# A change to a kernel

A Trainium2 kernel in raw Bass. Each change is traced through the code before it is run; then its result is given, and at the end why.

## The inputs

From the reference program:

~~~python
D_MODEL = 2048
BATCH = 1
SEQ = 256
DEPTH = 2
EPS = 1e-6
N_EVEN = (DEPTH + 1) // 2
N_ODD = DEPTH // 2
D_A = D_MODEL // 2
POOL_WINDOWS = (2, 4, 8, 16)
N_POOL_GROUPS = len(POOL_WINDOWS)
G_A = D_A // N_POOL_GROUPS
D_B = D_MODEL // 2
H_B = 4
DH_B = D_B // H_B
CHUNK = 128
D_IN_AB = D_A + 2 * D_B
D_MIX_AB = D_A + D_B
D_C = D_MODEL
CONV_K = 31
D_FF = ((8 * D_MODEL // 3 + 255) // 256) * 256
kernel_name = "hybrid_pool_sgu_conformer_block"
_drawn_inputs = setup_inputs
def setup_inputs(seed: int = 0) -> dict:
    key = jax.random.key(seed)
    ks = jax.random.split(key, 32)
    f32 = jnp.float32
    nrm = lambda k, shape, scale: (jax.random.normal(k, shape, f32) * scale).astype(f32)
    gain = lambda k, shape: 1.0 + 0.05 * jax.random.normal(k, shape, f32)
    bias = lambda k, shape: 0.02 * jax.random.normal(k, shape, f32)
    NE, NO, L = N_EVEN, N_ODD, DEPTH
    return {
        "x": jax.random.normal(ks[0], (BATCH, SEQ, D_MODEL), f32),
        "ab_norm_pre": gain(ks[1], (NE, D_MODEL)),
        "ab_w_in": nrm(ks[2], (NE, D_MODEL, D_IN_AB), D_MODEL ** -0.5),
        "a_w_group": nrm(ks[3], (NE, N_POOL_GROUPS, G_A, G_A), G_A ** -0.5),
        "a_scale": 0.5 + 0.1 * jax.random.normal(ks[4], (NE, D_A), f32),
        "b_ln_g": gain(ks[5], (NE, D_B)),
        "b_ln_b": bias(ks[6], (NE, D_B)),
        "b_w_s": nrm(ks[7], (NE, H_B, CHUNK, CHUNK), CHUNK ** -0.5),
        "b_b_s": gain(ks[8], (NE, H_B, CHUNK)),
        "ab_w_out": nrm(ks[9], (NE, D_MIX_AB, D_MODEL), D_MIX_AB ** -0.5),
        "ab_norm_post": gain(ks[10], (NE, D_MODEL)),
        "c_norm_pre": gain(ks[11], (NO, D_MODEL)),
        "c_w_pw1": nrm(ks[12], (NO, D_MODEL, 2 * D_C), D_MODEL ** -0.5),
        "c_b_pw1": bias(ks[13], (NO, 2 * D_C)),
        "c_w_dw": nrm(ks[14], (NO, CONV_K, D_C), CONV_K ** -0.5),
        "c_b_dw": bias(ks[15], (NO, D_C)),
        "c_ln_g": gain(ks[16], (NO, D_C)),
        "c_ln_b": bias(ks[17], (NO, D_C)),
        "c_w_pw2": nrm(ks[18], (NO, D_C, D_MODEL), D_C ** -0.5),
        "c_b_pw2": bias(ks[19], (NO, D_MODEL)),
        "c_norm_post": gain(ks[20], (NO, D_MODEL)),
        "f_norm_pre": gain(ks[21], (L, D_MODEL)),
        "f_w_gate": nrm(ks[22], (L, D_MODEL, D_FF), D_MODEL ** -0.5),
        "f_w_up": nrm(ks[23], (L, D_MODEL, D_FF), D_MODEL ** -0.5),
        "f_w_down": nrm(ks[24], (L, D_FF, D_MODEL), D_FF ** -0.5),
        "f_norm_post": gain(ks[25], (L, D_MODEL)),
    }
def setup_inputs(seed=0):
    import zlib
    import numpy as np
    out = dict(_drawn_inputs(seed))
    spreads = {}
    factors = {'b_ln_b': 5.994, 'c_b_pw1': 4.765, 'c_ln_b': 5.033, 'c_b_pw2': 3.196}
    for name, (base, spread) in spreads.items():
        noise = np.random.default_rng([zlib.crc32(name.encode()), seed]).standard_normal(out[name].shape)
        drawn = base * np.exp(spread * noise) if base else spread * noise
        out[name] = __import__('jax').numpy.asarray(drawn.astype(out[name].dtype))
    for name, factor in factors.items():
        out[name] = (out[name] * factor).astype(out[name].dtype)
    return out
~~~

## The kernel

This version passes the check below. Parts that the changes do not touch are left out, as marked.

~~~python
from contextlib import ExitStack
import concourse.bass as bass
import numpy as np
from concourse import mybir
F32 = mybir.dt.float32
F32R = mybir.dt.float32r
ALU = mybir.AluOpType
ACT = mybir.ActivationFunctionType
AX = mybir.AxisListType
P = 128
D = 2048
SEQ = 256
T = SEQ // P
KT = D // P
# ... lines 15 to 22 left out
UNIT = 1024
BANK = 512
# ... lines 25 to 27 left out
Q_V = 0
Q_CONST = 4
Q_A = 5
Q_U = 9
# ... lines 32 to 44 left out
V_ASCALE = 64
V_BA, V_BG, V_BDW, V_LNG, V_LNB = 72, 88, 104, 120, 136
# ... lines 47 to 49 left out
def used_count(q, s):
    before_consts = isinstance(q, int) and q < Q_CONST
    return (q if before_consts else q - 1) * 4 + (s + 1)
def lo_count(q, s, after_pool=False):
# ... lines 54 to 57 left out
def x_square(b, t, c):
    if b == 0:
        return 4 * t + c
    return 8 + 16 * (b - 1) + (6 * (t + 1) + c if b == 2 else 8 + 4 * t + c)
def by_tile_halves(t, c):
    return 4 * (c // 2) + 2 * t + c % 2
# ... lines 64 to 69 stand in the diff
def trunk(nc, d_x, d_units, d_vecs, d_taps, d_ident, d_bs, d_lng, d_lnb, d_bpw2, d_post, d_out):
    with ExitStack() as ctx:
        sb = lambda name, shape, dt=F32: ctx.enter_context(nc.sbuf_tensor(name, shape, dt))
        sem = lambda name: ctx.enter_context(nc.semaphore(name))
        x = sb("x", [P, T, D])
        xT_hi = sb("xT_hi", [P, KT, SEQ], F32R)
        xT_lo = sb("xT_lo", [P, KT, SEQ], F32R)
        raw = sb("raw", [P, 4, UNIT])
        w_hi = sb("w_hi", [P, 4, UNIT], F32R)
# ... lines 79 to 88 stand in the diff
        y_var = sb("y_var", [P, T, 2])
        x_var = sb("x_var", [P, T, 2])
        y_rs = sb("y_rs", [P, T])
        x_rs = sb("x_rs", [P, T])
        rs_diag = tok[:, 0:T * P].rearrange("p (t n) -> p t n", n=P)
        acc = ctx.enter_context(nc.psum_tensor("acc", [P, 8, BANK], F32))
        with ExitStack() as m:
            mb = lambda name, shape, dt=F32: m.enter_context(nc.sbuf_tensor(name, shape, dt))
            mix_hi = mb("mix_hi", [P, KT, SEQ], F32R)
            mix_lo = mb("mix_lo", [P, KT, SEQ], F32R)
# ... lines 99 to 108 left out
        with ExitStack() as m:
            mb = lambda name, shape, dt=F32: m.enter_context(nc.sbuf_tensor(name, shape, dt))
# ... lines 111 to 115 left out
            g_now = mb("g_now", [P, 2, PAD + SEQ])
            g_last = mb("g_last", [P, 2, PAD + SEQ])
            sig = mb("sig", [P, 2, 2, SEQ])
            lin = mb("lin", [P, 2, 2, SEQ])
            sq = mb("sq", [P, 2, 2, SEQ])
            prod = mb("prod", [P, 4, SEQ])
# ... lines 122 to 128 stand in the diff
            diag = mb("diag", [P, 2, SEQ])
        with ExitStack() as m:
            mb = lambda name, shape, dt=F32: m.enter_context(nc.sbuf_tensor(name, shape, dt))
            hT_hi = mb("hT_hi", [P, FT, SEQ], F32R)
            hT_lo = mb("hT_lo", [P, FT, SEQ], F32R)
        raw_landed = [sem(f"raw_landed{s}") for s in range(4)]
        x_landed = [[sem(f"x_landed{t}{h}") for h in range(2)] for t in range(T)]
        vecs_landed = sem("vecs_landed")
        ident_landed = sem("ident_landed")
# ... lines 138 to 146 left out
        units_used = sem("units_used")
        consts_set = sem("consts_set")
# ... lines 149 to 152 left out
        y_var_ready = sem("y_var_ready")
        y_rs_ready = sem("y_rs_ready")
        x_ready = sem("x_ready")
# ... lines 156 to 161 stand in the diff
        dve_step = sem("dve_step")
        in0_ready = sem("in0_ready")
        v_gelu = sem("v_gelu")
# ... lines 165 to 171 left out
        a_hi_ready = sem("a_hi_ready")
        a_lo_ready = sem("a_lo_ready")
        pooled_ready = sem("pooled_ready")
        pd_hi_ready = sem("pd_hi_ready")
        pd_lo_ready = sem("pd_lo_ready")
# ... lines 177 to 182 stand in the diff
        gb_lo_ready = sem("gb_lo_ready")
        gu0_ready = sem("gu0_ready")
        silu_ready = sem("silu_ready")
# ... lines 186 to 208 left out
        cT_lo_ready = sem("cT_lo_ready")
# ... lines 210 to 213 left out
        def wait_sum(eng, t, ready0, count0, q):
            if t == 0:
                eng.wait_ge(ready0, count0)
            else:
                eng.wait_ge(units_used, used_count(q, 3))
        def wait_y(eng, e, j, t):
            wait_sum(eng, t, y0_ready, 2 * e + j + 1, Y_LAST[e][j])
        def pairs(bank):
            return acc[:, bank, :].rearrange("p (k n) -> p k n", n=P)
        block = ctx.enter_context(nc.Block())
        @block.sync
# ... lines 225 to 240 stand in the diff
                    load(q, s)
            with sp.Fori(Q_POOL0 + 1, Q_POOL1 + 1) as q:
                for s in range(4):
                    sp.wait_ge(lo_ready_pool, lo_pool_count(q - 1, s))
                    load(q, s)
            with sp.Fori(Q_POOL1 + 1, Q_END) as q:
                for s in range(4):
                    sp.wait_ge(lo_ready, lo_count(q - 1, s, True))
                    load(q, s)
            for t in range(T):
                for h in range(2):
                    hs = slice(h * UNIT, (h + 1) * UNIT)
                    sp.wait_ge(x_ready, added(4, t, 2 * h + 1))
                    sp.dma_start(d_out[t * P:(t + 1) * P, hs], x[:, t, hs]).then_inc(out_stored, 16)
            sp.wait_ge(out_stored, 32 * T)
        @block.gpsimd
        def _(pool):
            def inv_root(ready, count, out, var, done):
                pool.wait_ge(ready, count)
                nc.gpsimd.tensor_tensor(out, var, pow_exp[:].to_broadcast([P, out.shape[-1]]), ALU.pow).then_inc(done, 1)
            def load_post(e):
                if e:
                    pool.wait_ge(y_gained, 8 * e)
                pool.dma_start(gpost[:], d_post[e:e + 1, :].to_broadcast([P, D])).then_inc(post_landed, 16)
# ... lines 265 to 267 left out
            def split(q, s):
                pool.wait_ge(hi_ready, hi_count(q, s))
                nc.gpsimd.tensor_tensor(w_lo[:, s, :], raw[:, s, :], w_hi[:, s, :],
                                        ALU.subtract).then_inc(lo_ready_pool, 1)
            def norm_out(e):
# ... lines 273 to 281 left out
                    split(Q_PW1, 2)
                    split(Q_PW1, 3)
                else:
# ... lines 285 to 295 stand in the diff
            w_s = raw[:, 3, BANK:].rearrange("p (h n) -> p h n", h=HEADS)
            nc.gpsimd.affine_select(out=w_s, in_=w_s, compare_op=ALU.is_ge, fill=0.0, base=0,
                                    pattern=[[0, HEADS], [1, P]], channel_multiplier=-1).then_inc(w_s_masked, 1)
# ... lines 299 to 302 left out
            norm_out(1)
            load_post(2)
            wait_y(pool, 1, 1, 1)
# ... lines 306 to 312 stand in the diff
            with pool.Fori(Q_PW1 + 1, Q_PW2) as q:
                for s in range(4):
                    split(q, s)
            pool.wait_ge(gate_ready, CCH)
            for n in range(2):
                nc.gpsimd.tensor_tensor(g_last[:, n, PAD:], lin[:, 1, n, :], sig[:, 1, n, :],
                                        ALU.mult).then_inc(glu_last_ready, 1)
# ... lines 320 to 335 left out
        def _(act):
            def split(q, s, gain=None, dst=None):
                act.wait_ge(raw_landed[s], (q + 1) * 16)
                if dst is None and not (isinstance(q, int) and q == 0):
                    act.wait_ge(units_used, used_count(q - (2 if isinstance(q, int) and q == Q_A else 1), s))
                out = w_hi[:, s, :] if dst is None else dst[:, s, :]
                scale = 1.0 if gain is None else vecs[:, gain:gain + 1]
                nc.scalar.activation(out, raw[:, s, :], ACT.Copy, scale=scale).then_inc(hi_ready, 1)
            def split_quad(q, gain=None, k0=0):
                for s in range(4):
                    split(q, s, None if gain is None else gain + k0 + s)
# ... lines 347 to 355 left out
            def square_x(b, t, cs):
                for c in cs:
                    if b:
                        act.wait_ge(x_ready, added(b, t, c))
                    else:
                        act.wait_ge(x_landed[t][c // 2], 16)
                    square(x_square(b, t, c), x[:, t, c * BANK:(c + 1) * BANK], x_sums[:, t, c:c + 1])
            def hi_xT(b, par, t, cs, gain=None):
                for c in cs:
                    act.wait_ge(x_turned, turned(b, t, c))
                    src = pairs(turn_bank(b, par, t, c))
                    dst = xT_hi[:, 4 * c:4 * c + 4, t * P:(t + 1) * P]
                    if gain is None:
                        nc.scalar.activation(dst, src, ACT.Copy).then_inc(xT_hi_ready, 1)
                    else:
                        for n in range(4):
                            g = gain + 4 * c + n
                            last = nc.scalar.activation(dst[:, n, :], src[:, n, :], ACT.Copy, scale=vecs[:, g:g + 1])
                        last.then_inc(xT_hi_ready, 1)
            def open_ffn(e, par, q, gain):
                b = e + 1
                square_y(e, par, 0, (2, 3))
                split(q, 0, gain)
                split(q, 1, gain + 1)
                hi_xT(b, par, 0, (0, 1))
                square_y(e, par, 1, (2, 3))
                split(q, 2, gain + 2)
                split(q, 3, gain + 3)
                hi_xT(b, par, 1, (0, 1))
                split_quad(q + 1, gain, 4)
                split(q + 2, 0, gain + 8)
                hi_xT(b, par, 0, (2, 3))
                split(q + 2, 1, gain + 9)
                hi_xT(b, par, 1, (2, 3))
                split(q + 2, 2, gain + 10)
                split(q + 2, 3, gain + 11)
                square_x(b, 0, range(4))
                square_x(b, 1, range(4))
                split_quad(q + 3, gain, 12)
# ... lines 395 to 424 stand in the diff
                nc.scalar.activation(vd_hi[:, t * DA:(t + 1) * DA], vm[:, t * DA:(t + 1) * DA],
                                     ACT.Copy).then_inc(v_hi_ready, 1)
            split_quad(Q_A + 2, ab, 8)
            split_quad(Q_A + 3, ab, 12)
            split_quad(Q_U, ab, 0)
            for t in range(T):
                wait_sum(act, t, in0_ready, 2, Q_A + 3)
# ... lines 432 to 438 stand in the diff
                nc.scalar.activation(vd_hi[:, g * BANK:(g + 1) * BANK], acc[:, 4 + g, :], ACT.Copy).then_inc(pd_hi_ready, 1)
            split_quad(Q_U + 2, ab, 8)
            for g in range(4):
                act.wait_ge(group_ready, g + 1)
                for n in range(2):
                    k = 2 * g + n
                    last = nc.scalar.activation(mix_hi[:, k, :], acc[:, 4 + g, n * SEQ:(n + 1) * SEQ], ACT.Copy,
                                                scale=vecs[:, V_ASCALE + k:V_ASCALE + k + 1])
                last.then_inc(ga_hi_ready, 1)
# ... lines 448 to 454 stand in the diff
                nc.scalar.activation(mix_hi[:, 8 + 2 * g:10 + 2 * g, :], vm[:, g * BANK:(g + 1) * BANK].rearrange(
                    "p (k n) -> p k n", n=SEQ), ACT.Copy).then_inc(gb_hi_ready, 1)
# ... lines 457 to 464 left out
            def ffn(layer, q0, gain, par, e):
                act.wait_ge(x_rs_ready, 2 * (e - 1) + 4)
                def silu(i, bank_par, t):
                    wait_sum(act, t, gu0_ready, i + (11 * layer + 1), i * 4 + (q0 + 3))
                    nc.scalar.activation(tok[:, t * DA + BANK:(t + 1) * DA], acc[:, 4 * bank_par + 2 * t, :],
                                         ACT.Silu, scale=x_rs[:, t:t + 1]).then_inc(silu_ready, 1)
                def hi_hid(i, bank_par, t):
                    act.wait_ge(hid_turned, i * 2 + (22 * layer + t + 1))
                    nc.scalar.activation(hT_hi[:, bass.ts(i, 4), t * P:(t + 1) * P], pairs(4 * bank_par + 2 * t),
                                         ACT.Copy).then_inc(hT_hi_ready, 1)
# ... lines 475 to 542 left out
            for j in range(TAPS):
                for n in range(2):
# ... lines 545 to 548 left out
                    nc.scalar.activation(prod[:, i % 4, :], g_last[:, n, j:j + SEQ], ACT.Copy,
                                         scale=taps[:, k, j:j + 1]).then_inc(prod_ready, 1)
# ... lines 551 to 559 left out
            for c in range(CCH):
                act.wait_ge(c_normed, c + 1)
                for n in range(2):
                    k = 2 * c + n
                    last = nc.scalar.activation(conv[:, k, :], conv[:, k, :], ACT.Silu, bias=vecs[:, V_LNB + k:V_LNB + k + 1],
                                                scale=vecs[:, V_LNG + k:V_LNG + k + 1])
# ... lines 566 to 580 left out
        def _(dve):
# ... lines 582 to 586 left out
            def split(q, s, gain=None, dst=None):
                dve.wait_ge(hi_ready, hi_count(q, s))
                out, hi = (w_lo, w_hi) if dst is None else dst
                if gain is None:
                    ins = nc.vector.tensor_tensor(out[:, s, :], raw[:, s, :], hi[:, s, :], ALU.subtract)
                else:
                    ins = nc.vector.scalar_tensor_tensor(out[:, s, :], raw[:, s, :], vecs[:, gain:gain + 1], hi[:, s, :],
                                                         ALU.mult, ALU.subtract)
                ins.then_inc(lo_ready, 1)
            def split_quad(q, gain=None, k0=0):
                for s in range(4):
                    split(q, s, None if gain is None else gain + k0 + s)
            def gain_y(e, par, t, cs):
                dve.wait_ge(post_landed, 16 * (e + 1))
                for c in cs:
                    dve.wait_ge(squared, y_square(e, t, c) + 1)
                    b = y_bank(par, t, c)
                    nc.vector.tensor_tensor(acc[:, b, :], acc[:, b, :], gpost[:, c * BANK:(c + 1) * BANK],
                                            ALU.mult).then_inc(y_gained, 1)
            def mean_square(sums, var, t, count, ready):
                dve.wait_ge(squared, count)
                after(nc.vector.reduce_sum(var[:, t, 0:1], sums[:, t, :], axis=AX.X))
                nc.vector.tensor_scalar(var[:, t, 1:2], var[:, t, 0:1], 1.0 / D, EPS, ALU.mult, ALU.add).then_inc(ready, 1)
            def spread_rs(b, t):
                dve.wait_ge(x_rs_ready, 2 * b + t + 1)
                nc.vector.tensor_scalar(rs_diag[:, t, :], ident[:], x_rs[:, t:t + 1], None, ALU.mult).then_inc(rs_diag_ready, 1)
            def add_y(e, par, t, cs):
                for c in cs:
                    dve.wait_ge(y_rs_ready, 2 * e + t + 1)
                    dve.wait_ge(y_gained, 8 * e + (2 * t + c if c < 2 else 2 + 2 * t + c) + 1)
                    xs = x[:, t, c * BANK:(c + 1) * BANK]
                    nc.vector.scalar_tensor_tensor(xs, acc[:, y_bank(par, t, c), :], y_rs[:, t:t + 1], xs,
# ... lines 619 to 625 stand in the diff
                    if gain is None:
                        nc.vector.tensor_tensor(dst, src, hi, ALU.subtract).then_inc(xT_lo_ready, 1)
                    else:
                        for n in range(4):
                            g = gain + 4 * c + n
                            last = nc.vector.scalar_tensor_tensor(dst[:, n, :], src[:, n, :], vecs[:, g:g + 1], hi[:, n, :],
                                                                  ALU.mult, ALU.subtract)
                        last.then_inc(xT_lo_ready, 1)
            def open_ffn(e, par, q, gain):
                b = e + 1
                mean_square(y_sums, y_var, 0, y_square(e, 0, 3) + 1, y_var_ready)
                add_y(e, par, 0, (0, 1))
                split(q, 0, gain)
                lo_xT(b, par, 0, (0, 1))
                split(q, 1, gain + 1)
                mean_square(y_sums, y_var, 1, y_square(e, 1, 3) + 1, y_var_ready)
                split(q, 2, gain + 2)
                add_y(e, par, 1, (0, 1))
                split(q, 3, gain + 3)
                lo_xT(b, par, 1, (0, 1))
                gain_y(e, par, 0, (2, 3))
                split(q + 1, 0, gain + 4)
                add_y(e, par, 0, (2, 3))
                split(q + 1, 1, gain + 5)
                gain_y(e, par, 1, (2, 3))
                split(q + 1, 2, gain + 6)
                add_y(e, par, 1, (2, 3))
                split(q + 1, 3, gain + 7)
                split(q + 2, 0, gain + 8)
                lo_xT(b, par, 0, (2, 3))
                split(q + 2, 1, gain + 9)
                lo_xT(b, par, 1, (2, 3))
                split(q + 2, 2, gain + 10)
                split(q + 2, 3, gain + 11)
# ... lines 660 to 683 stand in the diff
            for t in range(T):
                for h in range(2):
                    dve.wait_ge(v_gelu, 2 * t + h + 1)
                    last = nc.vector.bn_stats(bn[:, t, 6 * h:6 * h + 6], vm[:, t * DA + h * BANK:t * DA + (h + 1) * BANK])
# ... lines 688 to 691 left out
            for t in range(T):
# ... lines 693 to 696 left out
                nc.vector.tensor_tensor(vt, vt, tok[:, DA:D], ALU.add).then_inc(v_normed, 1)
# ... lines 698 to 702 left out
            for t in range(T):
                dve.wait_ge(v_hi_ready, t + 1)
                dve.wait_ge(v_normed, t + 1)
                nc.vector.tensor_tensor(vd_lo[:, t * DA:(t + 1) * DA], vm[:, t * DA:(t + 1) * DA],
                                        vd_hi[:, t * DA:(t + 1) * DA], ALU.subtract).then_inc(v_lo_ready, 1)
# ... lines 708 to 711 left out
            for h in range(HEADS):
                dve.wait_ge(mixed_ready, h + 1)
                nc.vector.tensor_tensor(vm[:, h * BANK:(h + 1) * BANK].rearrange("p (k n) -> p k n", n=P), pairs(h),
                                        bs[:, h:h + 1, :].to_broadcast([P, 4, P]), ALU.add).then_inc(mixed_kept, 1)
            split_quad(Q_U, ab, 0)
            for t in range(T):
# ... lines 718 to 725 stand in the diff
                nc.vector.tensor_tensor(vd_lo[:, g * BANK:(g + 1) * BANK], acc[:, 4 + g, :],
                                        vd_hi[:, g * BANK:(g + 1) * BANK], ALU.subtract).then_inc(pd_lo_ready, 1)
            split_quad(Q_U + 2, ab, 8)
            for g in range(4):
                dve.wait_ge(ga_hi_ready, g + 1)
                for n in range(2):
                    k = 2 * g + n
                    last = nc.vector.scalar_tensor_tensor(mix_lo[:, k, :], acc[:, 4 + g, n * SEQ:(n + 1) * SEQ],
                                                          vecs[:, V_ASCALE + k:V_ASCALE + k + 1], mix_hi[:, k, :],
                                                          ALU.mult, ALU.subtract)
# ... lines 736 to 741 stand in the diff
                nc.vector.tensor_tensor(vm[:, g * BANK:(g + 1) * BANK], acc[:, g, :], vm[:, g * BANK:(g + 1) * BANK],
                                        ALU.mult).then_inc(gated_ready, 1)
            for g in range(4):
                dve.wait_ge(gb_hi_ready, g + 1)
                nc.vector.tensor_tensor(mix_lo[:, 8 + 2 * g:10 + 2 * g, :], vm[:, g * BANK:(g + 1) * BANK].rearrange(
                    "p (k n) -> p k n", n=SEQ), mix_hi[:, 8 + 2 * g:10 + 2 * g, :], ALU.subtract).then_inc(gb_lo_ready, 1)
# ... lines 748 to 754 left out
            def ffn(layer, q0, gain, par, e):
                dve.wait_ge(x_rs_ready, 2 * (e - 1) + 4)
                def hidden(i, bank_par, t):
                    dve.wait_ge(silu_ready, i * 2 + (22 * layer + t + 1))
                    nc.vector.scalar_tensor_tensor(tok[:, t * DA:t * DA + BANK], acc[:, 4 * bank_par + 2 * t + 1, :],
                                                   x_rs[:, t:t + 1], tok[:, t * DA + BANK:(t + 1) * DA],
                                                   ALU.mult, ALU.mult).then_inc(hid_ready, 1)
                def lo_hid(i, bank_par, t):
                    dve.wait_ge(hT_hi_ready, i * 2 + (22 * layer + t + 1))
                    nc.vector.tensor_tensor(hT_lo[:, bass.ts(i, 4), t * P:(t + 1) * P], pairs(4 * bank_par + 2 * t),
                                            hT_hi[:, bass.ts(i, 4), t * P:(t + 1) * P], ALU.subtract).then_inc(hT_lo_ready, 1)
# ... lines 766 to 811 left out
            def convolve(c):
# ... lines 813 to 816 left out
                for j in range(TAPS):
                    for n in range(2):
                        m = acc[:, 7, n * SEQ:(n + 1) * SEQ]
                        src = g_now[:, n, j:j + SEQ]
# ... lines 821 to 861 left out
            for c in range(CCH):
                cs = conv[:, 2 * c:2 * c + 2, :]
# ... lines 864 to 884 left out
        def _(pe):
            mm = nc.tensor.matmul
# ... lines 887 to 893 left out
            def unit_by_token(s, lhs_hi, lhs_lo, k, par, t, start, stop):
                xh, xl = lhs_hi[:, k, t * P:(t + 1) * P], lhs_lo[:, k, t * P:(t + 1) * P]
                for xs, ws in ((xh, w_hi), (xh, w_lo), (xl, w_hi)):
                    for h in range(2):
                        last = mm(acc[:, 4 * par + 2 * t + h, :], xs, ws[:, s, h * BANK:(h + 1) * BANK],
                                  start=start and ws is w_hi and xs is xh, stop=stop and xs is xl)
                return last
            def block_by_channel(s, col, k, bank, half, start, stop):
                out = acc[:, bank, half * SEQ:(half + 1) * SEQ]
                wh, wl = w_hi[:, s, col:col + P], w_lo[:, s, col:col + P]
                mm(out, wh, xT_hi[:, k, :], start=start and half == 0, stop=False, skip_group_check=True)
                mm(out, wh, xT_lo[:, k, :], start=False, stop=False, skip_group_check=True)
                return mm(out, wl, xT_hi[:, k, :], start=False, stop=stop, skip_group_check=True)
            def quad(q, lhs_hi, lhs_lo, k0, par, start=False, stop=None, wait=None, after_pool=False, by_tile=False):
                order = [(t, s) for t in range(T) for s in range(4)] if by_tile else [(t, s) for s in range(4) for t in range(T)]
                for t, s in order:
                    if t == 0:
                        if after_pool:
                            pe.wait_ge(lo_ready, lo_count(q, s, True))
                        else:
                            wait_split(q, s)
                    if wait is not None:
                        wait(t, s)
                    last = unit_by_token(s, lhs_hi, lhs_lo, k0 + s, par, t, start and s == 0, stop is not None and s == 3)
                    if t == T - 1:
                        last.then_inc(units_used, 1)
                    elif stop is not None and s == 3:
# ... lines 921 to 973 stand in the diff
                    for k in range(8):
                        h = k // 2
                        for t in range(T):
                            pe.wait_ge(v_lo_ready, t + 1)
                            out = acc[:, h, (k % 2) * SEQ + t * P:(k % 2) * SEQ + (t + 1) * P]
# ... lines 979 to 986 left out
            for c in range(4):
                for s in range(4):
                    wait_split(Q_U + c, s)
                    for k in range(8):
                        last = block_by_channel(s, k * P, 4 * c + s, k // 2, k % 2, c == 0 and s == 0, c == 3 and s == 3)
                    last.then_inc(units_used, 1)
                if c == 0:
                    pe.wait_ge(a_lo_ready, 4)
                    for k in range(8):
                        g = k // 2
                        out = acc[:, 4 + g, (k % 2) * SEQ:(k % 2 + 1) * SEQ]
                        for t in range(T):
# ... lines 999 to 1004 left out
                            last = mm(o, mix_lo[:, a, ac], c_hi[:, band[0], band[1]], start=False, stop=t == 1,
                                      skip_group_check=True)
# ... lines 1007 to 1022 left out
            for j in range(2):
                for c in range(4):
                    if j == 0 and c >= 2:
                        pe.wait_ge(gb_lo_ready, 2 * c - 2)
                    end = j == 1 and c == 3
                    quad(Q_OUT + 4 * j + c, mix_hi, mix_lo, 4 * c, 1 - j, start=c == 0, stop=y0_ready if c == 3 else None,
# ... lines 1029 to 1035 stand in the diff
                        pe.wait_ge(hid_ready, i * 2 + (22 * layer + t + 1))
                        for n in range(4):
                            last = nc.tensor.transpose(pairs(4 * bank_par + 2 * t)[:, n, :],
                                                       tok[:, t * DA + n * P:t * DA + (n + 1) * P], ident[:])
# ... lines 1040 to 1063 left out
            def add_bias(j):
                for t in range(T):
                    for h in range(2):
                        mm(acc[:, 4 * j + 2 * t + h, :], ones[0:1, :], tok[0:1, j * UNIT + h * BANK:j * UNIT + (h + 1) * BANK],
                           start=True, stop=False)
            def conv_in(c, par, dynamic=True):
                for u in range(8):
                    s = u % 4
# ... lines 1072 to 1080 stand in the diff
                            last = block_by_channel(s, kk * 2 * CC + n * P, k, 4 * par + n % 2, n // 2, k == 0, k == KT - 1)
                    last.then_inc(units_used, 1)
            conv_in(0, 0, False)
# ... lines 1084 to 1093 left out
            for i in range(2 * TAPS):
                pe.wait_ge(prod_ready, i + 1)
                mm(acc[:, 4, (i % 2) * SEQ:(i % 2 + 1) * SEQ], ident[:], prod[:, i % 4, :], start=i == 0,
                   stop=i >= 2 * TAPS - 2, skip_group_check=True).then_inc(prod_used, 1)
            def sum_channels(n, values, squares, ready, squares_ready):
                for square in range(2):
                    pe.wait_ge(*(squares_ready if square else ready))
                    for b in range(2):
                        src = squares[:, b, :] if square else values[:, b, :]
# ... lines 1103 to 1106 left out
            pe.wait_ge(consts_set, 5)
# ... lines 1108 to 1114 left out
            for i in range(2):
                pe.wait_ge(cst_diag_ready, i + 1)
                mm(acc[:, 7 - i, 0:SEQ], ones[:], diag[:, i, :], start=True, stop=True).then_inc(cst_spread, 1)
            for j in range(2):
                if j:
                    add_bias(1)
                for c in range(4):
                    end = j == 1 and c == 3
                    wait = (lambda t, s: pe.wait_ge(cT_lo_ready, 2 * c + s // 2 + 1)) if j == 0 else None
                    quad(Q_PW2 + 4 * j + c, cT_hi, cT_lo, 4 * c, j, stop=y0_ready if c == 3 else None,
                         wait=turn_first(3, 1) if end else wait, by_tile=end)
            ffn(1, Q_F1, 3, 1, 0)
def bands():
    out = np.zeros((P, 4 * SEQ + 4 * P), np.float32)
    s, t = np.arange(SEQ)[:, None], np.arange(SEQ)[None, :]
    for g, w in enumerate(WINDOWS):
        m = np.where((t >= s) & (t - s < w), np.float32(1) / np.minimum(t + 1, w).astype(np.float32), np.float32(0))
# ... lines 1132 to 1154 left out
def kernel(x, ab_norm_pre, ab_w_in, a_w_group, a_scale, b_ln_g, b_ln_b, b_w_s, b_b_s, ab_w_out, ab_norm_post,
# ... lines 1156 to 1160 left out
    vecs = [ab_norm_pre[0], f_norm_pre[0], c_norm_pre[0], f_norm_pre[1], a_scale[0], c_b_pw1[0], c_b_dw[0],
# ... lines 1162 to 1181 left out
~~~

## The check

Each version is built for the chip and then run in the instruction-level simulator with its race detector on. The run must end, and the outputs must be finite and agree with the reference within bounds. A version can fail by a data race, a semaphore race, a deadlock, NaN or inf, wrong values, a read of memory that it has not written, or a refusal by the build. The simulator fills memory that was never written with NaN and refuses most reads of bytes that still belong to an earlier tile.

## Change 1, to the kernel above

~~~diff
--- before.py
+++ after.py
@@ -64,6 +64,8 @@
 def added(b, t, c):
     return 8 * (b - 1) + (4 * t + c if b % 2 == 0 else by_tile_halves(t, c)) + 1
 def turned(b, t, c):
+    return 8 * b + (2 * c + t if b == 0 else 4 * t + c if b == 2 else by_tile_halves(t, c)) + 1
+def parted(b, t, c):
     return 8 * b + (2 * c + t if b % 2 == 0 else by_tile_halves(t, c)) + 1
 def lo_pool_count(q, s):
     return (q - Q_POOL0) * 4 + (s + 1)
@@ -79,10 +81,12 @@
         w_lo = sb("w_lo", [P, 4, UNIT], F32R)
         gpost = sb("gpost", [P, D])
         tok = sb("tok", [P, D])
-        junk = sb("junk", [P, 2, BANK])
+        junk = sb("junk", [P, 2, BANK], mybir.dt.bfloat16)
         vecs = sb("vecs", [P, V_ALL])
         ident = sb("ident", [P, P])
         warm = sb("warm", [P, 1])
+        ones = sb("ones", [P, P])
+        rs_row = sb("rs_row", [P, 1, SEQ])
         pow_exp = sb("pow_exp", [P, 1])
         y_sums = sb("y_sums", [P, T, 4])
         x_sums = sb("x_sums", [P, T, 4])
@@ -122,7 +126,6 @@
             conv_sum = mb("conv_sum", [P, 2, SEQ])
             sq_sum = mb("sq_sum", [P, 2, SEQ])
             one_mean = mb("one_mean", [P, 1])
-            ones = mb("ones", [P, P])
             cst = mb("cst", [P, T, 2])
             cvar = mb("cvar", [P, T, 2])
             crs = mb("crs", [P, T])
@@ -156,6 +159,8 @@
         x_var_ready = sem("x_var_ready")
         x_rs_ready = sem("x_rs_ready")
         rs_diag_ready = sem("rs_diag_ready")
+        rs_spread = sem("rs_spread")
+        rs_row_ready = sem("rs_row_ready")
         x_turned = sem("x_turned")
         xT_hi_ready = sem("xT_hi_ready")
         xT_lo_ready = sem("xT_lo_ready")
@@ -177,6 +182,7 @@
         group_ready = sem("group_ready")
         ga_hi_ready = sem("ga_hi_ready")
         ga_lo_ready = sem("ga_lo_ready")
+        u_scaled = sem("u_scaled")
         u_gelu = sem("u_gelu")
         gated_ready = sem("gated_ready")
         gb_hi_ready = sem("gb_hi_ready")
@@ -225,16 +231,18 @@
         def _(sp):
             def load(q, s):
                 sp.dma_start(raw[:, s, :], d_units[q * 4 + s]).then_inc(raw_landed[s], 16)
-            for t in range(T):
-                for h in range(2):
-                    hs = slice(h * UNIT, (h + 1) * UNIT)
-                    sp.dma_start(x[:, t, hs], d_x[t * P:(t + 1) * P, hs]).then_inc(x_landed[t][h], 16)
-                if t == 0:
-                    sp.dma_start(ident[:], d_ident).then_inc(ident_landed, 16)
-                    sp.dma_start(vecs[:], d_vecs).then_inc(vecs_landed, 16)
-                    load(0, 0)
+            def load_x(t, h):
+                hs = slice(h * UNIT, (h + 1) * UNIT)
+                sp.dma_start(x[:, t, hs], d_x[t * P:(t + 1) * P, hs]).then_inc(x_landed[t][h], 16)
+            sp.dma_start(ident[:], d_ident).then_inc(ident_landed, 16)
+            load_x(0, 0)
+            load(0, 0)
+            sp.dma_start(vecs[:], d_vecs).then_inc(vecs_landed, 16)
+            load_x(1, 0)
             for s in range(1, 4):
                 load(0, s)
+            load_x(0, 1)
+            load_x(1, 1)
             with sp.Fori(1, Q_POOL0 + 1) as q:
                 for s in range(4):
                     sp.wait_ge(lo_ready, lo_count(q - 1, s))
@@ -285,11 +293,12 @@
                     for root in y if e == 3 else y + x_:
                         inv_root(*root)
             nc.gpsimd.memset(pow_exp[:], -0.5).then_inc(consts_set, 1)
+            nc.gpsimd.memset(ones[:], 1.0).then_inc(consts_set, 1)
             pool.wait_ge(consts_set, 1)
             norm_in(0)
             load_post(0)
             pool.dma_start(bs[:], d_bs[0:1].to_broadcast([P, HEADS, P])).then_inc(bs_landed, 16)
-            pool.wait_ge(x_turned, 8)
+            pool.wait_ge(rs_spread, 1)
             pool.dma_start(tok[:, 0:DA], d_lng[0:1, :].to_broadcast([P, DA])).then_inc(lngb_landed, 16)
             pool.dma_start(tok[:, DA:D], d_lnb[0:1, :].to_broadcast([P, DA])).then_inc(lngb_landed, 16)
             pool.wait_ge(raw_landed[3], 16 * (Q_CONST + 1))
@@ -306,7 +315,6 @@
             nc.gpsimd.memset(g_now[:, :, 0:PAD], 0.0).then_inc(consts_set, 1)
             nc.gpsimd.memset(g_last[:, :, 0:PAD], 0.0).then_inc(consts_set, 1)
             nc.gpsimd.memset(one_mean[:], 1.0 / D).then_inc(consts_set, 1)
-            nc.gpsimd.memset(ones[:], 1.0).then_inc(consts_set, 1)
             pool.dma_start(taps[:], d_taps).then_inc(taps_landed, 16)
             pool.wait_ge(x_turned, 24)
             pool.dma_start(tok[0:1, :], d_bpw2[0:1, :]).then_inc(bpw2_landed, 16)
@@ -395,30 +403,32 @@
             ab = V_PRE["ab"]
             act.wait_ge(consts_set, 1)
             nc.scalar.activation(warm[:], pow_exp[:], ACT.Square)
-            square_x(0, 0, range(4))
+            hi_xT(0, 1, 0, (0,))
             act.wait_ge(vecs_landed, 16)
             split(Q_V, 0, ab)
-            hi_xT(0, 1, 0, (0,))
-            square_x(0, 1, range(4))
-            split(Q_V, 1, ab + 1)
             hi_xT(0, 1, 1, (0,))
-            split(Q_V, 2, ab + 2)
-            split(Q_V, 3, ab + 3)
+            for s in range(1, 4):
+                split(Q_V, s, ab + s)
             for c in range(1, 4):
                 for t in range(T):
                     hi_xT(0, 1, t, (c,))
-            for k in range(1, 4):
-                split_quad(Q_V + k, ab, 4 * k)
+                split(Q_V + 1, c - 1, ab + 3 + c)
+            split(Q_V + 1, 3, ab + 7)
+            square_x(0, 0, range(4))
+            square_x(0, 1, range(4))
+            split_quad(Q_V + 2, ab, 8)
+            split_quad(Q_V + 3, ab, 12)
             for s in range(4):
                 if s == 3:
                     act.wait_ge(w_s_masked, 1)
                 split(Q_CONST, s, dst=c_hi)
             split_quad(Q_A, ab, 0)
+            act.wait_ge(x_rs_ready, 2)
             for t in range(T):
                 wait_sum(act, t, in0_ready, 1, Q_V + 3)
                 for h in range(2):
                     nc.scalar.activation(vm[:, t * DA + h * BANK:t * DA + (h + 1) * BANK], acc[:, 2 * t + h, :],
-                                         ACT.Gelu_apprx_tanh).then_inc(v_gelu, 1)
+                                         ACT.Gelu_apprx_tanh, scale=x_rs[:, t:t + 1]).then_inc(v_gelu, 1)
             split_quad(Q_A + 1, ab, 4)
             for t in range(T):
                 act.wait_ge(v_normed, t + 1)
@@ -432,7 +442,7 @@
                 for h in range(2):
                     n = t * 4 + h * 2
                     nc.scalar.activation(mix_hi[:, 8 + n:10 + n, :], acc[:, 4 + 2 * t + h, :].rearrange(
-                        "p (k n) -> p k n", n=SEQ), ACT.Copy).then_inc(a_hi_ready, 1)
+                        "p (k n) -> p k n", n=SEQ), ACT.Copy, scale=x_rs[:, t:t + 1]).then_inc(a_hi_ready, 1)
             split_quad(Q_U + 1, ab, 4)
             for g in range(4):
                 act.wait_ge(pooled_ready, g + 1)
@@ -448,7 +458,7 @@
             split_quad(Q_U + 3, ab, 12)
             split_quad(Q_OUT)
             for g in range(4):
-                act.wait_ge(units_used, used_count(Q_U + 3, 3))
+                act.wait_ge(u_scaled, g + 1)
                 nc.scalar.activation(acc[:, g, :], acc[:, g, :], ACT.Gelu_apprx_tanh).then_inc(u_gelu, 1)
             for g in range(4):
                 act.wait_ge(gated_ready, g + 1)
@@ -619,7 +629,7 @@
                                                    ALU.mult, ALU.add).then_inc(x_ready, 1)
             def lo_xT(b, par, t, cs, gain=None):
                 for c in cs:
-                    dve.wait_ge(xT_hi_ready, turned(b, t, c))
+                    dve.wait_ge(xT_hi_ready, parted(b, t, c))
                     src = pairs(turn_bank(b, par, t, c))
                     hi = xT_hi[:, 4 * c:4 * c + 4, t * P:(t + 1) * P]
                     dst = xT_lo[:, 4 * c:4 * c + 4, t * P:(t + 1) * P]
@@ -660,24 +670,27 @@
                 for t in range(T):
                     mean_square(x_sums, x_var, t, x_square(b, t, 3) + 1, x_var_ready)
                 split_quad(q + 3, gain, 12)
-            mean_square(x_sums, x_var, 0, x_square(0, 0, 3) + 1, x_var_ready)
-            dve.wait_ge(ident_landed, 16)
-            spread_rs(0, 0)
             ab = V_PRE["ab"]
+            lo_xT(0, 1, 0, (0,))
             dve.wait_ge(vecs_landed, 16)
             split(Q_V, 0, ab)
-            lo_xT(0, 1, 0, (0,))
-            mean_square(x_sums, x_var, 1, x_square(0, 1, 3) + 1, x_var_ready)
-            spread_rs(0, 1)
-            split(Q_V, 1, ab + 1)
             lo_xT(0, 1, 1, (0,))
-            split(Q_V, 2, ab + 2)
-            split(Q_V, 3, ab + 3)
+            for s in range(1, 4):
+                split(Q_V, s, ab + s)
             for c in range(1, 4):
                 for t in range(T):
                     lo_xT(0, 1, t, (c,))
-            for k in range(1, 4):
-                split_quad(Q_V + k, ab, 4 * k)
+                split(Q_V + 1, c - 1, ab + 3 + c)
+            split(Q_V + 1, 3, ab + 7)
+            split_quad(Q_V + 2, ab, 8)
+            for t in range(T):
+                mean_square(x_sums, x_var, t, x_square(0, t, 3) + 1, x_var_ready)
+            dve.wait_ge(ident_landed, 16)
+            for t in range(T):
+                spread_rs(0, t)
+            split_quad(Q_V + 3, ab, 12)
+            dve.wait_ge(rs_spread, 1)
+            nc.vector.tensor_copy(rs_row[:], acc[:, 4:5, 0:SEQ]).then_inc(rs_row_ready, 1)
             for s in range(4):
                 split(Q_CONST, s, dst=(c_lo, c_hi))
             split_quad(Q_A, ab, 0)
@@ -718,8 +731,9 @@
                 for h in range(2):
                     n = t * 4 + h * 2
                     dve.wait_ge(a_hi_ready, 2 * t + h + 1)
-                    nc.vector.tensor_tensor(mix_lo[:, 8 + n:10 + n, :], acc[:, 4 + 2 * t + h, :].rearrange(
-                        "p (k n) -> p k n", n=SEQ), mix_hi[:, 8 + n:10 + n, :], ALU.subtract).then_inc(a_lo_ready, 1)
+                    nc.vector.scalar_tensor_tensor(mix_lo[:, 8 + n:10 + n, :], acc[:, 4 + 2 * t + h, :].rearrange(
+                        "p (k n) -> p k n", n=SEQ), x_rs[:, t:t + 1], mix_hi[:, 8 + n:10 + n, :],
+                        ALU.mult, ALU.subtract).then_inc(a_lo_ready, 1)
             split_quad(Q_U + 1, ab, 4)
             for g in range(4):
                 dve.wait_ge(pd_hi_ready, g + 1)
@@ -736,6 +750,11 @@
                 last.then_inc(ga_lo_ready, 1)
             split_quad(Q_U + 3, ab, 12)
             split_quad(Q_OUT)
+            dve.wait_ge(rs_row_ready, 1)
+            dve.wait_ge(units_used, used_count(Q_U + 3, 3))
+            for g in range(4):
+                u = acc[:, g, :].rearrange("p (k n) -> p k n", n=SEQ)
+                nc.vector.tensor_tensor(u, u, rs_row[:].to_broadcast([P, 2, SEQ]), ALU.mult).then_inc(u_scaled, 1)
             dve.wait_ge(mixed_kept, HEADS)
             for g in range(4):
                 dve.wait_ge(u_gelu, g + 1)
@@ -921,53 +940,70 @@
                         last.then_inc(stop, 1)
             def turn_x(b, par, t, cs):
                 for c in cs:
-                    if b % 2:
+                    if b == 0:
+                        pe.wait_ge(x_landed[t][c // 2], 16)
+                        if c >= 2:
+                            pe.wait_ge(xT_lo_ready, parted(0, t, c - 2))
+                    elif b == 2:
+                        pe.wait_ge(rs_diag_ready, T + t + 1)
+                    else:
                         pe.wait_ge(x_ready, added(b, t, c))
-                    else:
-                        pe.wait_ge(rs_diag_ready, b + t + 1)
-                        if b == 0 and c >= 2:
-                            pe.wait_ge(xT_lo_ready, turned(0, t, c - 2))
                     for n in range(4):
                         k = 4 * c + n
                         src, dst = x[:, t, k * P:(k + 1) * P], pairs(turn_bank(b, par, t, c))[:, n, :]
-                        if b % 2:
+                        if b == 2:
+                            last = mm(dst, src, rs_diag[:, t, :], start=n == 0, stop=n == 3, skip_group_check=True)
+                        else:
                             last = nc.tensor.transpose(dst, src, ident[:])
-                        else:
-                            last = mm(dst, src, rs_diag[:, t, :], start=n == 0, stop=n == 3, skip_group_check=True)
                     last.then_inc(x_turned, 1)
             def turn_first(b, y_par):
                 def before(t, s):
                     if t == 1 and s == 3:
                         turn_x(b, y_par, 0, (0, 1))
                 return before
-            def open_stage(q, b, y_par, par, turn, after_pool=False):
+            def open_ffn(q, b, y_par, par, after_pool):
                 for t in range(T):
                     for s in range(4):
-                        for other, cs in turn.get((t, s), ()):
-                            turn_x(b, y_par, other, cs)
+                        if t == 0 and s == 3:
+                            turn_x(b, y_par, 1, (0, 1))
                         if t == 0:
                             if after_pool:
                                 pe.wait_ge(lo_ready, lo_count(q, s, True))
                             else:
                                 wait_split(q, s)
                         if s == 0:
-                            pe.wait_ge(xT_lo_ready, turned(b, t, b % 2))
+                            pe.wait_ge(xT_lo_ready, parted(b, t, 1))
                         last = unit_by_token(s, xT_hi, xT_lo, s, par, t, s == 0, False)
                         if t == T - 1:
                             last.then_inc(units_used, 1)
             def x_quads(q, b, y_par, par, stop, after_pool=False):
                 for c in range(1, 4):
-                    pe.wait_ge(xT_lo_ready, turned(b, 1, c))
+                    pe.wait_ge(xT_lo_ready, parted(b, 1, c))
                     def turn_rest(t, s):
                         if t == 0 and s >= 2:
                             turn_x(b, y_par, s - 2, (2, 3))
                     quad(q + c, xT_hi, xT_lo, 4 * c, par, stop=stop if c == 3 else None, after_pool=after_pool,
                          wait=turn_rest if c == 1 and b % 2 else None)
             pe.wait_ge(ident_landed, 16)
-            open_stage(Q_V, 0, 1, 0, {
-                (0, 0): [(0, (0,))], (0, 2): [(1, (0,))], (1, 0): [(0, (1,)), (1, (1,))],
-                (1, 1): [(0, (2,)), (1, (2,))], (1, 2): [(0, (3,)), (1, (3,))]})
-            x_quads(Q_V, 0, 1, 0, in0_ready)
+            def turn_next(c):
+                def before(t, s):
+                    if t == 0 and s in ((3,) if c == 0 else (1, 2)):
+                        for tile in range(T):
+                            turn_x(0, 1, tile, (c + s if c else 1,))
+                    elif c == 0 and s == 0:
+                        pe.wait_ge(xT_lo_ready, parted(0, t, 0))
+                return before
+            turn_x(0, 1, 0, (0,))
+            turn_x(0, 1, 1, (0,))
+            for c in range(4):
+                if c:
+                    pe.wait_ge(xT_lo_ready, parted(0, 1, c))
+                quad(Q_V + c, xT_hi, xT_lo, 4 * c, 0, start=c == 0, stop=in0_ready if c == 3 else None,
+                     wait=turn_next(c) if c < 2 else None)
+            pe.wait_ge(consts_set, 2)
+            pe.wait_ge(rs_diag_ready, T)
+            mm(acc[:, 4, 0:SEQ], ones[:], tok[:, 0:SEQ], start=True, stop=True).then_inc(rs_spread, 1)
+            pe.wait_ge(rs_row_ready, 1)
             for c in range(4):
                 quad(Q_A + c, xT_hi, xT_lo, 4 * c, 1, start=c == 0, stop=in0_ready if c == 3 else None)
                 if c == 2:
@@ -1029,7 +1065,7 @@
                          wait=turn_first(1, 0) if end else None, by_tile=end)
             def ffn(layer, q0, b, y_par, par):
                 pool = layer == 1
-                open_stage(q0, b, y_par, par, {(0, 3): [(1, (0, 1))]}, pool)
+                open_ffn(q0, b, y_par, par, pool)
                 x_quads(q0, b, y_par, par, gu0_ready, pool)
                 def turn_hidden(i, bank_par):
                     for t in range(T):
@@ -1072,9 +1108,9 @@
                     q = c * 2 + (Q_PW1 + u // 4)
                     pe.wait_ge(lo_ready_pool, lo_pool_count(q, s))
                     if not dynamic and c == 0 and u % 2 == 0:
-                        pe.wait_ge(xT_lo_ready, turned(2, 1, u // 2))
+                        pe.wait_ge(xT_lo_ready, parted(2, 1, u // 2))
                         if u == 0:
-                            pe.wait_ge(xT_lo_ready, turned(2, 0, 1))
+                            pe.wait_ge(xT_lo_ready, parted(2, 0, 1))
                     for kk in range(2):
                         k = 2 * u + kk
                         for n in range(4):
~~~

### Trace

1. The hunks in order.
- `turned` gets a `4 * t + c` order for b == 2. `parted` keeps the old formula and replaces `turned` on `xT_hi_ready` and `xT_lo_ready`.
- `junk` becomes bfloat16. `ones` moves to the outer scope, and `rs_row` [P,1,256] is new.
- `rs_spread`, `rs_row_ready` and `u_scaled` are new semaphores.
- SP reorders the first loads of `x`, `ident`, `vecs` and the units.
- Pool sets `ones` second on `consts_set`. The `tok` load now waits on `rs_spread`.
- ACT reorders its opening and scales `vm` and `mix_hi` by `x_rs`. Its u-gelu waits on `u_scaled`.
- DVE reorders its opening, copies bank 4 into `rs_row`, and scales banks 0-3 in place.
- PE transposes raw `x` for b == 0, uses `quad` with `turn_next`, then runs a ones-matmul into bank 4. `open_stage` becomes `open_ffn`, and `conv_in` waits use `parted`.

2. Arithmetic of the new normalisation. `rs_diag` is `tok[:, 0:256]`, with tile t's reciprocal roots on a diagonal. `ones.T @ tok[:, 0:SEQ]` gives every partition rs of token n, 256 fp32 columns, which fits one bank. V and A outputs have tokens on partitions, so `scale=x_rs[:, t:t + 1]` is right there. U outputs have tokens on the free axis, so the multiply by `rs_row` is right. The factor is now applied after the matmul, once per path. The values agree.

3. Bank 4. Is its last turned block still being read when the ones-matmul writes? PE has passed `parted(0, 1, 3)` = 8, so all eight `lo_xT` are complete, and each followed its `hi_xT`. Q_A then starts banks 4-7 only after `pe.wait_ge(rs_row_ready, 1)`. That pair of waits orders it.

4. `tok`. The `d_lng` load overwrites the diagonal after `pool.wait_ge(rs_spread, 1)`, and that increment is attached to the matmul that reads it. `ones` is written by Pool and PE waits `consts_set` 2. The total stays 5 for the later `pe.wait_ge(consts_set, 5)`; intermediate waits on this semaphore, if any, are in lines left out.

5. Operand legality. The in-place multiply has one PSUM tensor input (`u`) and one SBUF input, with fp32 output. The `a_lo` operation likewise takes one PSUM tensor, an SBUF pointer scalar and an SBUF tensor. The PSUM page of the Trainium skill allows one PSUM tensor input on VectorE, so both are legal. `junk` in bf16 is an SBUF output, and the sums go to fp32 `x_sums`; the body of `square` is left out.

6. ACT and DVE on u. DVE waits `units_used` for Q_U + 3, scales bank g and increments `u_scaled`. ACT waits g + 1 before it touches bank g, while DVE has moved on to g + 1. The later DVE product waits `u_gelu`. No bank is shared at one time.

7. Now the opening, first trips. PE turns (t0,c0) and (t1,c0), so `x_turned` = 2. `quad(Q_V, ...)` has s-major order. At s = 0 it waits for split (0,0) and `parted(0, t, 0)` = 1, 2. ACT runs `hi_xT` (0,0), split (0,0), `hi_xT` (1,0), then splits (0,1), (0,2), (0,3). DVE mirrors it. None of these needs a later turn. At (t0, s3) PE calls `wait_split` for (0,3), already supplied, then `turn_next(0)` turns c = 1 for both tiles: `x_turned` = 4, matching `turned(0, 0, 1)` = 3 and `turned(0, 1, 1)` = 4.

8. Second quad, c = 1. PE waits `parted(0, 1, 1)` = 4. ACT's loop trip c = 1 does both `hi_xT` and then `split(Q_V + 1, 0)`, which needs `units_used` for (0,0), reached. DVE supplies lo for both and lo of (1,0). PE runs s = 0 for both tiles.

9. At (t0, s1) of that quad, does the turn come before or after the wait for the weights? The code in `quad` reads `if t == 0:` ... `wait_split(q, s)` and only then `if wait is not None: wait(t, s)`. So PE must first see split (Q_V + 1, 1), and only then does `turn_next(1)` turn c + s = 2. The body of `wait_split` is left out, but the unit's matmuls read slot 1 of `w_hi` and `w_lo`, so it has to require that split.

10. Who makes split (Q_V + 1, 1)? ACT's trip c = 2 is `hi_xT(0, 1, t, (c,))` for both tiles, followed by `split(Q_V + 1, c - 1, ab + 3 + c)`, with c - 1 = 1. The `hi_xT` waits `act.wait_ge(x_turned, turned(0, 0, 2))` = 5. `x_turned` stands at 4, and only PE raises it.
The cycle is:
- PE waits for the lo of (1,1);
- DVE has that split after its own `lo_xT` of c = 2, and its split waits for `hi_ready` of (1,1);
- ACT has (1,1) behind `hi_xT` c = 2;
- that needs the fifth turn, which PE issues after the wait.

11. Could another producer break it? `x_turned` is incremented only in `turn_x`, and before this point the calls are the two explicit ones and `turn_next(0)`: four in all. ACT executes its queue in order, so split (1,1) cannot overtake. Loads are no way out either, since SP only fills `raw`. In contrast, the old `open_stage` called `turn_x` before `wait_split` and had all turns done within the first quad, and `turn_rest` in `x_quads` meets an ACT stream where `split_quad(q + 1, gain, 4)` precedes `hi_xT` of (2, 3). The new opening has neither property.

12. Remaining place: `turned` for b == 2 as `4 * t + c`. The PE calls and the ACT calls for b = 2 are in lines left out, so nothing is decided there. It lies far beyond the stall in any case.

13. Weighing. The cycle in step 10 depends on no timing: on every schedule PE stops at split (Q_V + 1, 1) and ACT at `x_turned` 5, after which DVE, Pool and SP starve. No earlier race was found in the opening. The forecast is a deadlock in the second V quad.

Verdict before the run: it deadlocks (chance of passing: 3 in 100).

### Result

The version deadlocked.

~~~text
DeadlockException: Deadlock detected!
simulate(): machine quiescent with 21 timeline(s) still parked — deadlock:
  core 0 I-11753: parked on SemWait { wait: SyncWait { sync_type: semaphore, id: 117, ant_name: Some("lo_ready"), wait_mode: sem_ge_reg, wait_value: None, wait_reg: Some("SP_tmp_81") }, receive_overhead_ns: 0 }
  core 0 I-230: parked on SemWait { wait: SyncWait { sync_type: semaphore, id: 128, ant_name: Some("x_var_ready"), wait_mode: sem_ge_imm, wait_value: Some(1), wait_reg: None }, receive_overhead_ns: 35 }
  core 0 I-2394: parked on SemWait { wait: SyncWait { sync_type: semaphore, id: 134, ant_name: Some("xT_hi_ready"), wait_mode: sem_ge_imm, wait_value: Some(5), wait_reg: None }, receive_overhead_ns: 7 }
[cut]
~~~

## Trying a fix

Step 10 found this fault. `xT_hi_ready` at 5 is DVE's `lo_xT(0, 1, 0, (2,))`; `x_var_ready` 1 is starved behind it. The rest is cut. PE's `s in ((3,) if c == 0 else (1, 2))` turns c = 2 and c = 3 one unit too late.

~~~diff
--- before.py
+++ after.py
@@ -988,7 +988,7 @@
             def turn_next(c):
                 def before(t, s):
-                    if t == 0 and s in ((3,) if c == 0 else (1, 2)):
+                    if t == 0 and s in ((3,) if c == 0 else (0, 1)):
                         for tile in range(T):
-                            turn_x(0, 1, tile, (c + s if c else 1,))
+                            turn_x(0, 1, tile, (c + s + 1 if c else 1,))
                     elif c == 0 and s == 0:
                         pe.wait_ge(xT_lo_ready, parted(0, t, 0))
~~~

The c = 2 turns now follow split (Q_V + 1, 0), and the c = 3 turns follow split (Q_V + 1, 1), which is the order ACT and DVE already use. The `parted(0, t, c - 2)` waits are met before each turn, so reuse of the turn banks stays guarded. Two risks remain: the left-out b == 2 calls beside the new `4 * t + c`, and left-out intermediate waits on `consts_set`, now that `ones` is its second increment. Chance of passing: 77 in 100.

The patched version passed the check.

The run confirms that turning c = 2 and c = 3 one unit earlier cures the deadlock. No wait is added or dropped, and no part of the change is given up. The two risks in the forecast were guesses about left-out lines; the pass shows neither as a fault in the simulator. Both edited lines ran together, so neither is proven alone, and the patched version was not run on a chip. The forecast's sentence on the reuse of the turn banks rests also on `turn_bank`, whose body is left out.

## Why change 1 failed

The rule comes from the code: a turn that ACT needs must not stand behind a wait that only ACT and DVE can satisfy, when either of them queues its part of that split behind its own work on the turned block. Here both do. The earlier passing kernel was protected because `open_stage` called `turn_x` before its split wait and issued all eight turns within the first V quad.

The Trainium skill's TensorE page makes ScalarE and VectorE strict FIFO, so these waits would hang a chip too; not run.

The trace in hindsight. The forecast of a deadlock was right. Steps 9 and 10 decided it, and their counts hold on recount.

Step 4 is false where it says of `consts_set` that "intermediate waits on this semaphore, if any, are in lines left out". Printed ones are `act.wait_ge(consts_set, 1)`, `pool.wait_ge(consts_set, 1)` and `pe.wait_ge(consts_set, 2)`. Step 11 is false where it says that SP only fills `raw`: SP also loads `x`, `ident` and `vecs`. None of these loads raises `x_turned`, so its conclusion holds.

Step 9 rested on the omitted body of `wait_split`, and step 5 on that of `square`; step 12 left the omitted calls for b = 2 open. The pass does not show those lines, but in the simulator the new `turned`, the bf16 `junk` and the bank 4 reuse raised nothing.

To carry over. When transposes are issued from a hook inside a matmul loop, check whether the hook runs before or after that loop's operand wait, and whether the operand's producer queues it behind work that needs those transposes.
